# A change to a kernel

A Trainium2 kernel in raw Bass. Each change is traced through the code before it is run; then its result is given, and at the end why.

## The inputs

From the reference program:

~~~python
D_MODEL = 2048
BATCH = 1
SEQ = 256
DEPTH = 1
ATT_HEAD_DIM = 128
ATT_HEADS_PER_GROUP = 8
DILATION_GROUPS = ((128, 1), (512, 4), (2048, 16))
N_ATT_GROUPS = len(DILATION_GROUPS)
ATT_GROUP_WIDTH = ATT_HEADS_PER_GROUP * ATT_HEAD_DIM
ROPE_DIM = ATT_HEAD_DIM // 4
ROPE_THETA = 500000.0
ATT_BLOCK = 128
RET_HEADS = 8
RET_QK_DIM = D_MODEL // 16
RET_V_DIM = 2 * RET_QK_DIM
RET_CHUNK = 128
RET_ROT_BASE = 10000.0
N_EXPERT_GROUPS = 4
EXPERTS_PER_GROUP = 8
N_EXPERTS = N_EXPERT_GROUPS * EXPERTS_PER_GROUP
TOP_K = 2
EXPERT_HIDDEN = D_MODEL // 4
MOE_BLOCK = 128
ALPHA = (2.0 * DEPTH) ** 0.25
BETA = (8.0 * DEPTH) ** -0.25
LN_EPS = 1e-5
NEG_INF = -1e30
IN_SPLITS = (N_ATT_GROUPS * ATT_GROUP_WIDTH,) * 3 + (RET_HEADS * RET_QK_DIM,) * 2 + (RET_HEADS * RET_V_DIM,) * 2 + (D_MODEL,) * 2
IN_WIDTH = sum(IN_SPLITS)
kernel_name = "hybrid_dilated_attn_retention_hmoe_deepnorm"
_drawn_inputs = setup_inputs
def setup_inputs(seed: int = 0) -> dict:
    key = jax.random.key(seed)
    ks = jax.random.split(key, 17)
    f32 = jnp.float32
    L, D = DEPTH, D_MODEL
    nrm = lambda k, shape, scale: jax.random.normal(k, shape, f32) * scale
    return {
        "x": nrm(ks[0], (BATCH, SEQ, D), 1.0),
        "positions": jnp.broadcast_to(jnp.arange(SEQ, dtype=jnp.int32), (BATCH, SEQ)),
        "w_in": nrm(ks[1], (L, D, IN_WIDTH), D ** -0.5),
        "w_branch_attn": nrm(ks[2], (L, ATT_GROUP_WIDTH, D), ATT_GROUP_WIDTH ** -0.5),
        "w_branch_ret": nrm(ks[3], (L, RET_HEADS * RET_V_DIM, D), (RET_HEADS * RET_V_DIM) ** -0.5),
        "w_out": nrm(ks[4], (L, D, D), BETA * D ** -0.5),
        "ln1_scale": 1.0 + nrm(ks[5], (L, D), 0.02),
        "ln1_bias": nrm(ks[6], (L, D), 0.02),
        "w_group_router": nrm(ks[7], (L, D, N_EXPERT_GROUPS), D ** -0.5),
        "b_group_router": nrm(ks[8], (L, N_EXPERT_GROUPS), 0.01),
        "w_expert_router": nrm(ks[9], (L, N_EXPERT_GROUPS, D, EXPERTS_PER_GROUP), D ** -0.5),
        "b_expert_router": nrm(ks[10], (L, N_EXPERT_GROUPS, EXPERTS_PER_GROUP), 0.01),
        "w_expert_gate": nrm(ks[11], (L, N_EXPERTS, D, EXPERT_HIDDEN), D ** -0.5),
        "w_expert_up": nrm(ks[12], (L, N_EXPERTS, D, EXPERT_HIDDEN), D ** -0.5),
        "w_expert_down": nrm(ks[13], (L, N_EXPERTS, EXPERT_HIDDEN, D), BETA * EXPERT_HIDDEN ** -0.5),
        "ln2_scale": 1.0 + nrm(ks[14], (L, D), 0.02),
        "ln2_bias": nrm(ks[15], (L, D), 0.02),
    }
def setup_inputs(seed=0):
    import zlib
    import numpy as np
    out = dict(_drawn_inputs(seed))
    spreads = {}
    factors = {'b_group_router': 18.636, 'b_expert_router': 8.0, 'ln2_scale': 7.768, 'ln2_bias': 7.664}
    for name, (base, spread) in spreads.items():
        noise = np.random.default_rng([zlib.crc32(name.encode()), seed]).standard_normal(out[name].shape)
        drawn = base * np.exp(spread * noise) if base else spread * noise
        out[name] = __import__('jax').numpy.asarray(drawn.astype(out[name].dtype))
    for name, factor in factors.items():
        out[name] = (out[name] * factor).astype(out[name].dtype)
    return out
~~~

## The kernel

This version passes the check below. Parts that the changes do not touch are left out, as marked.

~~~python
import math
from contextlib import ExitStack
import numpy as np
import concourse.bass as bass
from concourse import mybir
F32 = mybir.dt.float32
F32R = mybir.dt.float32r
I32 = mybir.dt.int32
ALU = mybir.AluOpType
ACT = mybir.ActivationFunctionType
AX_X = mybir.AxisListType.X
P = 128
SEQ = 256
TOK = SEQ // P
D = 2048
KD = D // P
CH = 512
# ... lines 18 to 27 left out
NE, NGRP, EPG = 32, 4, 8
HID = 512
KH = HID // P
ROWS = 64
ASSIGN = SEQ * 2
MORE = ASSIGN // ROWS
ALPHA = 2.0 ** 0.25
# ... lines 35 to 54 left out
TPC = KD // KT
# ... lines 56 to 65 left out
READ = {c: TPC * c + TPC - 1 + LAG for c in range(NC)}
# ... lines 67 to 89 left out
KQ = 8
# ... lines 91 to 93 left out
QS = KD // KQ
X_BANKS = 6
X_AFTER = ((0,), (1,), (2, 3), (4, 5), (6, 7))
ANGLES_AT, TRIG_AT, TABLES_AT = (4, 5, 6), 7, 8
EARLY = {14: 2, 30: 0}
ROUTER_AT = (3, 4, 5, 6, 7, 8, 9)
WR_LOADS = 1 + NGRP + 2 * 2 + 2
Z_TURN = {10: 0, 18: 1, 26: 2}
# ... lines 102 to 108 stand in the diff
C_INV = C_ID + P
NI = ROT_A + ROT_R
C_FIRST = C_INV + NI
C_TRI = C_FIRST
C_QS = C_TRI + P
C_KS = C_QS + 2 * TOK * HH
C_MASK = C_KS + 2 * TOK * HH
C_END = C_MASK + KEYS
R_IOTA = 0
R_U = R_IOTA + ASSIGN
R_ONE = R_U + P
R_E = R_ONE + P
R_P = R_E + NE
R_ROW = R_P + 1
R_ID = R_ROW + 1
R_END = R_ID + P
def constants():
# ... lines 126 to 150 left out
    route[:, R_IOTA:R_IOTA + ASSIGN] = np.arange(ASSIGN)
# ... lines 152 to 155 left out
    route[:, R_ROW] = t % ROWS
    route[:, R_ID:R_ID + P] = np.eye(P)
    return first, route
def build(nc, x, positions, w_in, w_branch_attn, w_branch_ret, w_out, ln1_scale, ln1_bias,
# ... lines 160 to 168 left out
    XH = at("XH", 0, [KD, SEQ], F32R)
    XL = at("XL", 16, [KD, SEQ], F32R)
# ... lines 171 to 190 left out
    ON = at("ON", 203.2, [TOK, DH])
# ... lines 192 to 198 left out
    RS = at("RS", 206.85, [TOK])
    EPS = at("EPS", 207.75, [TOK])
    BST = at("BST", 206.9, [TOK, 6])
    MV = at("MV", 206.95, [TOK, 2])
# ... lines 203 to 216 left out
    MT = at("MT", 164, [KD, SEQ])
    MH = at("MH", 0, [KD, SEQ], F32R)
    ML = at("ML", 16, [KD, SEQ], F32R)
    Z = at("Z", 180, [TOK, D])
# ... lines 221 to 224 left out
    ZHL = at("ZHL", 4, [KD, 2, TOK, P], F32R)
    XT = at("XT", 0, [KD, ASSIGN + ROWS])
    RC = at("RC", 196, [R_END])
    WR = at("WR", 199.75, [KD, NGRP + NE])
    WST = at("WST", 188, [4, NGRP, 4 * EPG])
    WSG = at("WSG", 190, [4, 4 * NGRP])
    WRB = at("WRB", 190.25, [KD, NGRP + NE])
    LSN = at("LSN", 192.55, [2, KD])
    RCC = at("RCC", 192.7, [2, NGRP + NE])
    LSB = at("LSB", 202.05, [2, KD])
    BR_B = at("BR_B", 202.2, [NGRP + NE])
    SEL = at("SEL", 60, [TOK, ASSIGN], F32R)
    SELF = at("SELF", 48, [TOK, ASSIGN])
# ... lines 238 to 240 left out
    RSTD1 = at("RSTD1", 202.7, [TOK])
    NHF = at("NHF", 202.75, [TOK])
    NMR = at("NMR", 202.82, [TOK])
# ... lines 244 to 272 left out
    START = small("START", [NE])
# ... lines 274 to 277 left out
    XPOS = small("XPOS", [2, TOK])
    YPOS = small("YPOS", [2, TOK])
    BLK = at("BLK", 54.25, [TOK, NE])
    VAL = small("VAL", [4])
    ITAB = small("ITAB", [2 * MORE + 1 + NE], I32)
    XE = at("XE", 36, [KD, ROWS])
# ... lines 284 to 286 left out
    HT = at("HT", 46, [KH, ROWS])
    YH = at("YH", 48, [2 * CH], F32R)
    YL = at("YL", 52, [2 * CH], F32R)
    S1B = at("S1B", 64, [D])
    B1B = at("B1B", 72, [D])
    S2B = at("S2B", 64, [D])
    B2B = at("B2B", 72, [D])
    DIAG = at("DIAG", 56, [2, 2 * TOK, P])
# ... lines 295 to 297 left out
    YPR = at("YPR", 176, [2 * SEQ])
    WTR = at("WTR", 178, [2 * SEQ])
# ... lines 300 to 303 left out
    PBASE = at("PBASE", 200.3, [1])
    WROW = at("WROW", 200.4, [1])
    PS = ctx.enter_context(nc.psum_tensor("PS", [P, 8, CH], F32))
# ... lines 307 to 309 left out
    def sem(name):
        return ctx.enter_context(nc.semaphore(name))
    raw_landed = [sem(f"raw_landed{i}") for i in range(RING)]
    hi_done, lo_done, tile_used = sem("hi_done"), sem("lo_done"), sem("tile_used")
    sums_read = sem("sums_read")
    x_landed = [sem(f"x_landed{q}") for q in range(4)]
    warm_ready = sem("warm_ready")
    pos_landed, c_landed, m_landed = sem("pos_landed"), sem("c_landed"), sem("m_landed")
    x_turned, x_high, x_low, red_done, trig_done = (sem("x_turned"), sem("x_high"), sem("x_low"),
                                                    sem("red_done"), sem("trig_done"))
    nat_ready, rotated, g_used = sem("nat_ready"), sem("rotated"), sem("g_used")
    turned, turn_read = sem("turned"), sem("turn_read")
    scored, masked, exped = sem("scored"), sem("masked"), sem("exped")
    p_turned, pt_act, pt_dve, o_done, o_norm = (sem("p_turned"), sem("pt_act"), sem("pt_dve"),
                                                sem("o_done"), sem("o_norm"))
    r_scored, r_masked, r_done, r_stats, r_rstd, r_norm, r_turned, r_read = (
        sem("r_scored"), sem("r_masked"), sem("r_done"), sem("r_stats"), sem("r_rstd"),
        sem("r_norm"), sem("r_turned"), sem("r_read"))
    b_high, b_low, m_ready, m_turned, m_read = (sem("b_high"), sem("b_low"), sem("m_ready"),
                                                sem("m_turned"), sem("m_read"))
    y_read, xc_landed, z_done = sem("y_read"), sem("xc_landed"), sem("z_done")
    m_high, m_low = sem("m_high"), sem("m_low")
    rc_landed, wr_landed, ln_stats, ln_rstd, nmr_ready = (
        sem("rc_landed"), sem("wr_landed"), sem("ln_stats"), sem("ln_rstd"), sem("nmr_ready"))
    router_ready, cc_sums, cc_read, z3_done, zt_turned, zt_read, lg_sums = (
# ... lines 335 to 348 stand in the diff
        sem("xe_ready"), sem("tanh_done"), sem("h_ready"),
        sem("h_turned"), sem("ht_ready"))
    y_act, y_dve, g_ready, spread, added = (sem("y_act"), sem("y_dve"), sem("g_ready"),
                                            sem("spread"), sem("added"))
    s1_landed, s2_landed, scaled, c_stats, c_rstd, rows_done, stored = (
        sem("s1_landed"), sem("s2_landed"), sem("scaled"), sem("c_stats"), sem("c_rstd"),
        sem("rows_done"), sem("stored"))
    x_rows = x.rearrange("b (t p) d -> p (b t) d", p=P)
    out_rows = out.rearrange("b (t p) d -> p (b t) d", p=P)
    w_in_k = w_in.rearrange("l (k p) n -> p (l k) n", p=P)
    w_a_k = w_branch_attn.rearrange("l (k p) n -> p (l k) n", p=P)
    w_r_k = w_branch_ret.rearrange("l (k p) n -> p (l k) n", p=P)
    w_o_k = w_out.rearrange("l (k p) n -> p (l k) n", p=P)
    gate_w = w_expert_gate.rearrange("l e (j p k) h -> p (l e) j (k h)", p=P, k=KQ)
# ... lines 363 to 369 stand in the diff
        eng.wait_ge(lo_done, tile + 1)
        eng.dma_start(RAW[:, i % RING], src).then_inc(raw_landed[i % RING], 16)
    def split_high(act, tile, i, turn):
        act.wait_ge(raw_landed[i % RING], (turn + i // RING) * 16 + 16)
        act.wait_ge(tile_used, tile + 1)
        act.activation(WH[:, i % RING], RAW[:, i % RING], ACT.Copy).then_inc(hi_done, 1)
    def split_low(dve, tile, i):
        dve.wait_ge(hi_done, tile + 1)
        dve.tensor_tensor(WL[:, i % RING], RAW[:, i % RING], WH[:, i % RING].bitcast(F32),
                          ALU.subtract).then_inc(lo_done, 1)
    def multiply_tile(pe, tile, i, high, low, k0, bank, first, last):
        pe.wait_ge(lo_done, tile + RING + 1)
        for j in range(KT):
            for t in range(TOK):
                hs, ls = (s[:, k0 + j, t * P:(t + 1) * P] for s in (high, low))
                wh, wl = WH[:, i % RING, j], WL[:, i % RING, j]
                end = last and j == KT - 1
                pe.matmul(PS[:, bank + t], hs, wh, start=first and j == 0, stop=False)
                pe.matmul(PS[:, bank + t], hs, wl, start=False, stop=False)
                mm = pe.matmul(PS[:, bank + t], ls, wh, start=False, stop=end)
# ... lines 390 to 393 left out
    def _(sp):
# ... lines 395 to 398 left out
        for half in range(2):
            for c, (_, _, col, step) in enumerate(CHUNKS):
# ... lines 401 to 431 left out
        def load_router(m):
# ... lines 433 to 437 left out
            elif m <= NGRP:
# ... lines 439 to 441 left out
            else:
# ... lines 443 to 446 left out
                sp.dma_start(LSB[:, m - NGRP - 1].rearrange("p (j k) -> p j k", k=KQ),
                             v.rearrange("l (j p k) -> p (l j) k", p=P, k=KQ),
# ... lines 449 to 464 left out
        for n in range(OUT):
            j, i = divmod(n, TPC)
            load_tile(sp, T3 + n, n, w_o_k[:, KT * i:KT * i + KT, j * CH:(j + 1) * CH])
            if n == 12:
                sp.wait_ge(m_low, KD)
# ... lines 470 to 473 left out
            if n == 11:
                sp.wait_ge(m_turned, 8)
                sp.dma_start(RC[:], route_consts).then_inc(rc_landed, 16)
            if n in LATE:
                if n == 10:
                    sp.wait_ge(y_read, 8)
                load_slot(0, 0, LATE[n])
        sp.wait_ge(tile_used, T4 + RING)
        sp.dma_start(S1B[:], ln1_scale.broadcast_to((P, D))).then_inc(s1_landed, 16)
        sp.dma_start(B1B[:], ln1_bias.broadcast_to((P, D))).then_inc(s1_landed, 16)
        load_gate_up(1, 1)
        with sp.Fori(0, NE - 2) as i:
# ... lines 486 to 492 stand in the diff
        n_more = sp.value_load(ITAB[0:1, 2 * MORE:2 * MORE + 1], min_val=0, max_val=MORE)
        with sp.If(n_more > 0):
            with sp.Fori(0, MORE) as i:
                with sp.If(i < n_more):
                    sp.wait_ge(d_used, (NE + 1) * (UNITS - GU))
                    expert = sp.value_load(ITAB[0:1, bass.ds(i, 1)], min_val=0, max_val=NE - 1)
                    load_gate_up(i + NE, expert)
                    load_down(i + NE, expert)
        for n in range(2 * TOK):
            sp.wait_ge(rows_done, n + 1)
            t, c0 = n // 2, (n % 2) * 2 * CH
            sp.dma_start(out_rows[:, t, c0:c0 + 2 * CH], Z[:, t, c0:c0 + 2 * CH]).then_inc(stored, 16)
        sp.wait_ge(stored, 16 * 2 * TOK)
    @block.tensor
    def _(pe):
# ... lines 508 to 510 left out
        def keep_busy(bank, count, ones, zeros):
            for _ in range(count):
                pe.matmul(PS[:, bank], ones, zeros, start=True, stop=True)
        pe.wait_ge(warm_ready, 1)
        keep_busy(0, 3, SM[:, 0:P], SM[:, P:P + CH])
# ... lines 516 to 545 left out
        def att_turn(half, h):
            pe.wait_ge(exped, half * HH + h + 1)
            for n in range(9):
                bank, col = (S0, n) if n < 3 else (S1 + (n - 3) // 4, (n - 3) % 4)
                mm = pe.transpose(PS[:, bank, col * P:(col + 1) * P], SM[:, n * P:(n + 1) * P], ident)
            mm.then_inc(p_turned, 1)
        def att_values(half, h):
# ... lines 553 to 555 left out
            for t in range(TOK):
                terms = [(g, k) for g in range(NG) for k in range(t + 1)]
                for n, (g, k) in enumerate(terms):
# ... lines 559 to 604 left out
        for half in range(2):
            for p in range(TILES):
# ... lines 607 to 629 left out
                for n, (q, kind, a, t) in enumerate(TURNS):
# ... lines 631 to 639 left out
        for n in range(BR):
            j, a, i = branch_tile(n)
            if i == 0:
                if j:
                    pe.wait_ge(y_read, 2 * (j - 1) + (1 if a else 2))
                elif a:
# ... lines 646 to 658 left out
        rid = RC[:, R_ID:R_ID + P]
        NR = NGRP + NE
        def turn_z(j, t):
            for b in range(4):
                mm = pe.transpose(PS[:, 6 + t, b * P:(b + 1) * P],
                                  Z[:, t, j * CH:(j + 1) * CH].rearrange("p (c b) -> p b c", b=4)[:, b], rid)
# ... lines 665 to 671 left out
        for n in range(OUT):
# ... lines 673 to 698 left out
            if n == CC_AT:
                pe.wait_ge(zt_read, TOK)
                pe.matmul(PS[:, 6, 0:2 * NR], RC[:, R_ONE:R_ONE + P], RCC[:].rearrange("p m n -> p (m n)"),
# ... lines 702 to 704 left out
        upper, ones = RC[:, R_U:R_U + P], RC[:, R_ONE:R_ONE + P]
# ... lines 706 to 709 left out
            pe.wait_ge(zt_read, 3 * TOK + t + 1)
            logits_of(3, t)
        keep_busy(2, FILL, rid, RC[:, R_IOTA:R_IOTA + CH])
        pe.wait_ge(assigned, 1)
        pe.matmul(PS[:, 1, PL:PL + 2 * NE], upper, AC[:].rearrange("p t e -> p (t e)"), start=True, stop=False)
        pe.matmul(PS[:, 1, PL + NE:PL + 2 * NE], ones, AC[:, 0], start=False, stop=False)
        pe.matmul(PS[:, 1, PL:PL + 2 * NE], ones, CUM[:].rearrange("p t e -> p (t e)"), start=False,
                  stop=True).then_inc(placed, 1)
# ... lines 718 to 746 stand in the diff
            mm.then_inc(xt_sums, 1)
        def gate_up(item, q, rows, more=False):
            for m in range(2):
                pe.wait_ge(w_landed[2 * q + m], item * 16 + (32 if more and q == 0 else 16))
            for j in range(KQ):
                k = KQ * q + j
                for m in range(2):
                    mm = pe.matmul(PS[m * ROWS:(m + 1) * ROWS, 0], rows[:, k, 0:ROWS],
                                   W[:, 2 * q + m, j * HID:(j + 1) * HID], start=k == 0, stop=k == KD - 1)
            mm.then_inc(gu_used, 2)
        def turn_hidden(item):
            for b in range(KH):
                mm = pe.transpose(PS[:, 1, b * ROWS:(b + 1) * ROWS],
                                  HB[0:ROWS].rearrange("p (c b) -> p b c", b=KH)[:, b],
                                  RC[0:ROWS, R_ID:R_ID + ROWS])
            mm.then_inc(h_turned, 1)
        def turn_hidden_more(item):
            pe.wait_ge(h_ready, item + 1)
            for b in range(KH):
                mm = pe.matmul(PS[:, 1, b * ROWS:(b + 1) * ROWS],
                               HB[0:ROWS].rearrange("p (c b) -> p b c", b=KH)[:, b],
                               RC[0:ROWS, R_ID:R_ID + ROWS], start=True, stop=True)
            mm.then_inc(h_turned, 1)
        def down(item, blocks, first=False, last=False, more=False):
            slot = 0 if last else GU
            for b in blocks:
# ... lines 773 to 776 left out
                if b % KB2 == 0:
                    pe.wait_ge(w_landed[slot + b // KB2], item * 16 + (32 if last else 0 if more else 16))
                for n in range(2):
                    for m in range(2):
                        col = (b % KB2) * D + (2 * m + n) * CH
                        mm = pe.matmul(PS[m * ROWS:(m + 1) * ROWS, 2 + n], HT[:, b],
# ... lines 783 to 786 left out
        def spread_rows(item, t):
            if t == 0:
                pe.wait_ge(g_ready, item + 1)
            for n in range(2):
                pe.wait_ge(added, item * 4 + (2 * t + n + 1))
                for part, y, ready in ((0, YH, y_act), (1, YL, y_dve)):
                    if t == 0:
                        pe.wait_ge(ready, item * 2 + (n + 1))
                    for m in range(2):
                        mm = pe.matmul(PS[:, 4 + 2 * n + m], GS[m * ROWS:(m + 1) * ROWS, t * P:(t + 1) * P],
# ... lines 797 to 828 stand in the diff
            pe.wait_ge(h_ready, i + 2)
            pe.wait_ge(xe_ready, i + 3)
            gate_up(i + 2, 0, XE)
            turn_hidden(i + 1)
            spread_rows(i, 0)
            gate_up(i + 2, 1, XE)
            spread_rows(i, 1)
            down(i + 1, range(KH))
        pe.wait_ge(h_ready, NE)
        turn_hidden(NE - 1)
        down(NE - 1, (0, 1), last=True)
        spread_rows(NE - 2, 0)
        down(NE - 1, (2,), last=True)
        spread_rows(NE - 2, 1)
        down(NE - 1, (3,), last=True)
        for t in range(TOK):
            spread_rows(NE - 1, t)
        n_more = pe.value_load(ITAB[0:1, 2 * MORE:2 * MORE + 1], min_val=0, max_val=MORE)
        with pe.If(n_more > 0):
            with pe.Fori(0, MORE) as i:
                with pe.If(i < n_more):
                    pe.wait_ge(xe_ready, i + (NE + 1))
                    for q in range(QS):
                        gate_up(i + NE, q, XE, more=True)
# ... lines 853 to 857 left out
    def _(act):
# ... lines 859 to 861 left out
        def high_x(b):
            act.wait_ge(x_turned, b + 1)
            act.activation(XH[:, 2 * b:2 * b + 2].rearrange("p k n -> p (k n)"), PS[:, 2 + b % X_BANKS],
                           ACT.Copy).then_inc(x_high, 1)
        def read_chunk(half, c):
# ... lines 867 to 869 left out
            if c in NATS:
# ... lines 871 to 873 left out
                elif before:
                    act.wait_ge(g_used, half * len(GRS) + GRS.index(before[-1]) + 1)
                if kind == "gr":
                    act.activation(TH[:], src, ACT.Tanh, scale=0.5)
                act.activation(NAT[:], src, ACT.Copy).then_inc(nat_ready, 1)
            elif kind == "va":
                act.activation(VA[:, g], src, ACT.Copy).then_inc(sums_read, 1)
            elif kind == "vr":
                act.activation(VR[:, g], src, ACT.Copy).then_inc(sums_read, 1)
            else:
                dst = GT[:, half:half + 1, g // 2, :, (g % 2) * CH:(g % 2 + 1) * CH]
                act.activation(dst.rearrange("p o t n -> p (o t) n"), src, ACT.Tanh,
                               scale=0.5).then_inc(sums_read, 1)
        def read_turn(half, n, kind, a, t):
# ... lines 888 to 896 left out
            act.activation(dst, src, ACT.Copy).then_inc(turn_read, 1)
        def att_exp(half, h):
            act.wait_ge(masked, half * HH + h + 1)
            act.activation(SM[:, 0:NG * P], SM[:, 0:NG * P], ACT.Exp, bias=NM[:, 0:1],
                           accum_out=SUM[:, 0:1])
            act.activation(SM[:, NG * P:KEYS], SM[:, NG * P:KEYS], ACT.Exp, bias=NM[:, 1:2],
                           accum_out=SUM[:, 1:2]).then_inc(exped, 1)
        def att_pt(half, h):
            act.wait_ge(p_turned, half * HH + h + 1)
            act.activation(PT[:, NG * P:KEYS], PS[:, S1:S2 + 1].rearrange("p b n -> p (b n)")[:, 0:NG * SEQ],
                           ACT.Copy).then_inc(pt_act, 1)
        def ret_read(half, h):
            act.wait_ge(r_turned, half * HH + h + 1)
            act.activation(RT[:, half * 2 * HH + 2 * h:half * 2 * HH + 2 * h + 2].rearrange("p f n -> p (f n)"), PS[:, S2],
                           ACT.Copy).then_inc(r_read, 1)
        def branch_high(q):
            for k in (2 * q, 2 * q + 1):
                high, src = (OH[:, k], OT[:, k]) if k < HEADS else (RH[:, k - HEADS], RT[:, k - HEADS])
                act.activation(high, src, ACT.Copy).then_inc(b_high, 1)
        for half in range(2):
            for p in range(TILES):
# ... lines 918 to 931 left out
                for n, (q, kind, a, t) in enumerate(TURNS):
# ... lines 933 to 944 left out
        def read_merged(j, t):
            act.wait_ge(m_turned, TOK * j + t + 1)
            act.activation(MT[:, 4 * j:4 * j + 4, t * P:(t + 1) * P],
                           PS[:, S0 + t].rearrange("p (b n) -> p b n", b=4),
                           ACT.Copy, scale=0.5).then_inc(m_read, 1)
        def merged_high(q):
            for k in (2 * q, 2 * q + 1):
                act.activation(MH[:, k], MT[:, k], ACT.Copy).then_inc(m_high, 1)
# ... lines 953 to 966 left out
        for n in range(OUT):
# ... lines 968 to 973 left out
                merged_high(M_PAIRS[n])
            if n in Z_COPY:
                act.wait_ge(zt_turned, TOK * (Z_COPY[n] + 1))
                if Z_COPY[n]:
                    act.wait_ge(lg_sums, TOK * Z_COPY[n])
                for t in range(TOK):
                    act.activation(ZTJ[t][:], PS[:, 6 + t], ACT.Copy).then_inc(zt_read, 1)
        for t in range(TOK):
# ... lines 982 to 993 stand in the diff
        act.activation(V2[:], V2[:], ACT.Exp).then_inc(v_exp, 1)
        def hidden_tanh(item):
# ... lines 996 to 1009 stand in the diff
                           ACT.Copy).then_inc(ht_ready, 1)
        def y_high(item):
            act.wait_ge(d_used, (item + 2) * (UNITS - GU))
            act.wait_ge(w_ready, item + 1)
            for n in range(2):
                act.activation(YH[:, n * CH:(n + 1) * CH], PS[:, 2 + n], ACT.Copy,
                               scale=WROW[:, 0:1]).then_inc(y_act, 1)
        with act.Fori(0, NE - 1) as i:
            hidden_copy(i)
            hidden_tanh(i + 1)
# ... lines 1020 to 1022 left out
        n_more = act.value_load(ITAB[0:1, 2 * MORE:2 * MORE + 1], min_val=0, max_val=MORE)
        with act.If(n_more > 0):
            with act.Fori(0, MORE) as i:
                with act.If(i < n_more):
                    hidden_tanh(i + NE)
# ... lines 1028 to 1030 left out
    def _(dve):
        dve.memset(SM[:, 0:P + CH], 0.0).then_inc(warm_ready, 1)
        def angles(part):
            if part == 0:
# ... lines 1035 to 1045 left out
            c2 = float(np.float32(math.floor((2 * math.pi - c1) * 2 ** 21) / 2 ** 21))
            c3 = 2 * math.pi - c1 - c2
            if part == 1:
                whole = 1.5 * 2.0 ** 23
                dve.tensor_scalar(TURN[:], TURN[:], whole, whole, ALU.add, ALU.subtract)
# ... lines 1051 to 1055 left out
            if part == 2:
# ... lines 1057 to 1070 left out
        def low_x(b):
            dve.wait_ge(x_high, b + 1)
            dve.tensor_tensor(XL[:, 2 * b:2 * b + 2].rearrange("p k n -> p (k n)"), PS[:, 2 + b % X_BANKS],
                              XH[:, 2 * b:2 * b + 2].rearrange("p k n -> p (k n)").bitcast(F32),
                              ALU.subtract).then_inc(x_low, 1)
        def rotate(half, c):
# ... lines 1077 to 1081 left out
            def rows(tab, a, b):
                return tab[:, :, None, a:b].broadcast_to((P, TOK, HH, b - a))
            dve.tensor_tensor(tmp[:, :, :, 0:n], nat[:, :, :, n:2 * n], rows(sin, 0, n), ALU.mult)
            dve.tensor_tensor(tmp[:, :, :, n:2 * n], nat[:, :, :, 0:n], rows(sin, n, 2 * n), ALU.mult)
            dve.drain()
            dve.tensor_tensor(nat[:, :, :, 0:2 * n], nat[:, :, :, 0:2 * n], rows(cos, 0, 2 * n), ALU.mult)
            dve.drain()
            last = dve.tensor_tensor(nat[:, :, :, 0:2 * n], nat[:, :, :, 0:2 * n], tmp[:, :, :, 0:2 * n],
                                     ALU.add)
            if kind in ("qa", "ka"):
                last.then_inc(rotated, 1)
# ... lines 1093 to 1105 left out
        def att_mask(half, h):
# ... lines 1107 to 1110 left out
            for t, (a, b, src) in enumerate((
# ... lines 1112 to 1121 left out
        def att_norm(half, h):
            dve.wait_ge(o_done, half * HH + h + 1)
            for t in range(TOK):
                last = dve.tensor_scalar(ON[:, t], PS[:, S0, t * P:(t + 1) * P], RS[:, t:t + 1], None, ALU.mult)
            last.then_inc(o_norm, 1)
# ... lines 1127 to 1132 left out
        def ret_norm(half, h):
# ... lines 1134 to 1137 left out
            for t in range(TOK):
                last = dve.bn_aggr(MV[:, t], BST[:, t])
            last.then_inc(r_stats, 1)
            dve.wait_ge(r_rstd, half * HH + h + 1)
            for t in range(TOK):
                dve.tensor_scalar(RN[:, t], PS[:, S1, t * RV:(t + 1) * RV], MV[:, t, 0:1], RSTD[:, t:t + 1],
                                  ALU.subtract, ALU.mult)
# ... lines 1145 to 1148 left out
        def branch_low(q):
            for k in (2 * q, 2 * q + 1):
# ... lines 1151 to 1153 left out
                dve.tensor_tensor(low, src, high.bitcast(F32), ALU.subtract).then_inc(b_low, 1)
# ... lines 1155 to 1206 left out
        def router_weights(m):
            if m == 0:
                dve.wait_ge(wr_landed, 16 * WR_LOADS)
                raw = WSG[:].rearrange("p j (b g) -> p (j b) g", b=4)
                for w, v in ((WR, 0), (WRB, 1)):
                    dve.tensor_tensor(w[:, :, 0:NGRP], raw, LSN[:, v, :, None].broadcast_to((P, KD, NGRP)), ALU.mult)
            elif m <= 4:
                ks = slice(4 * (m - 1), 4 * m)
                raw = WST[:, m - 1].rearrange("p g (b e) -> p b g e", b=4)
                for w, v in ((WR, 0), (WRB, 1)):
                    dve.tensor_tensor(w[:, ks, NGRP:NR].rearrange("p b (g e) -> p b g e", g=NGRP), raw,
                                      LSN[:, v, ks, None, None].broadcast_to((P, 4, NGRP, EPG)), ALU.mult)
# ... lines 1219 to 1229 left out
        def residual(j):
# ... lines 1231 to 1234 left out
            dve.scalar_tensor_tensor(Z[:, :, j * CH:(j + 1) * CH], XC[:], ALPHA,
                                     PS[:, out_pair(j):out_pair(j) + 2], ALU.mult, ALU.add).then_inc(z_done, 1)
            dve.drain()
            for t in range(TOK):
                dve.bn_stats(BS1[:, t, j], Z[:, t, j * CH:(j + 1) * CH])
        def merged_low(q):
            for k in (2 * q, 2 * q + 1):
                dve.wait_ge(m_high, k + 1)
                dve.tensor_tensor(ML[:, k], MT[:, k], MH[:, k].bitcast(F32), ALU.subtract).then_inc(m_low, 1)
# ... lines 1244 to 1258 left out
        for t in range(TOK):
            dve.scalar_tensor_tensor(Z[:, t, 3 * CH:D], XC[:, t], ALPHA, PS[:, out_pair(3) + t], ALU.mult,
# ... lines 1261 to 1263 left out
        for t in range(TOK):
            dve.bn_stats(BS1[:, t, 3], Z[:, t, 3 * CH:D])
        dve.drain()
        for t in range(TOK):
            last = dve.bn_aggr(MV1[:, t], BS1[:, t].rearrange("p j s -> p (j s)"))
        last.then_inc(ln_stats, 1)
        dve.wait_ge(ln_rstd, 1)
        dve.scalar_tensor_tensor(NMR[:], MV1[:, :, 0], -1.0, RSTD1[:], ALU.mult, ALU.mult).then_inc(nmr_ready, 1)
        dve.drain()
        for t in range(TOK):
            dve.scalar_tensor_tensor(LOGB[:, t], CC[:, 0], NMR[:, t:t + 1], CC[:, 1], ALU.mult, ALU.add)
        dve.drain()
        for t in range(TOK):
            dve.wait_ge(lg_sums, 3 * TOK + t + 1)
            dve.scalar_tensor_tensor(LOG[:, t], PS[:, 4 + t, 0:NR], RSTD1[:, t:t + 1], LOGB[:, t], ALU.mult, ALU.add)
# ... lines 1279 to 1281 left out
        def row(c0, n):
            return RC[:, c0:c0 + n][:, None, :].broadcast_to((P, TOK, n))
        def first_max(vals, n, top, index, tmp):
# ... lines 1285 to 1288 left out
            dve.scalar_tensor_tensor(tmp, tmp, float(n), row(R_E, n), ALU.mult, ALU.add)
# ... lines 1290 to 1293 left out
        dve.tensor_tensor(GOH[:], row(R_E, NGRP), over(GIX, NGRP), ALU.not_equal)
        dve.tensor_tensor(G4[:], LOG[:, :, 0:NGRP], over(GMX, NGRP), ALU.subtract).then_inc(g_max, 1)
# ... lines 1296 to 1303 left out
        dve.tensor_tensor(A[:, 0], row(R_E, NE), over(IX[:, 0], NE), ALU.is_equal)
        dve.tensor_tensor(LATER[:, 0], row(R_E, NE), over(IX[:, 0], NE), ALU.is_gt)
# ... lines 1306 to 1308 left out
        first_max(E32B[:], NE, V2[:], IX[:, 1], T32[:])
        dve.tensor_tensor(A[:, 1], row(R_E, NE), over(IX[:, 1], NE), ALU.is_equal)
        dve.tensor_tensor(LATER[:, 1], row(R_E, NE), over(IX[:, 1], NE), ALU.is_gt)
        dve.tensor_tensor(V2[:], V2[:], V1[:], ALU.subtract).then_inc(v_diff, 1)
        dve.drain()
        dve.tensor_tensor(AC[:], A[:, 0], A[:, 1], ALU.add)
        dve.tensor_tensor(LATER[:, 0], LATER[:, 0], LATER[:, 1], ALU.add)
        dve.drain()
# ... lines 1317 to 1326 stand in the diff
            dve.drain()
            dve.tensor_reduce(dst[:].rearrange("p n t -> p (n t)"),
                              PICK[:].rearrange("p n t e -> p (n t) e"), AX_X, ALU.add)
            dve.drain()
# ... lines 1331 to 1349 stand in the diff
        dve.tensor_scalar(WT[:, 0], V2[:], 1.0, None, ALU.add)
        dve.drain()
        dve.tensor_tensor(WT[:, 0], WT[:, 0], GSUM[:], ALU.mult)
        dve.drain()
        dve.reciprocal(WT[:, 0], WT[:, 0])
        dve.drain()
        dve.tensor_tensor(WT[:, 1], WT[:, 0], V2[:], ALU.mult)
        dve.drain()
# ... lines 1358 to 1372 left out
        dve.tensor_tensor(RANK[:], places, over_tiles(START), ALU.subtract)
        dve.tensor_scalar(NOV[:], NS[:], float(ROWS), None, ALU.is_gt)
        dve.drain()
        for b in range(2, SEQ // ROWS):
            dve.scalar_tensor_tensor(NOV[:], NS[:], float(b * ROWS), NOV[:], ALU.is_gt, ALU.add)
# ... lines 1378 to 1380 left out
        dve.tensor_scalar(BLK[:], RANK[:], float(ROWS), None, ALU.is_ge)
        dve.tensor_scalar(PA[:], OVS[:], float(NE - 1), None, ALU.add)
        dve.drain()
        dve.tensor_tensor(PA[:], PA[:], RC[:, R_E:R_E + NE], ALU.subtract)
# ... lines 1385 to 1387 left out
        dve.tensor_tensor(BLK[:], BLK[:], row(R_E, NE), ALU.add)
        dve.drain()
        dve.scalar_tensor_tensor(BLK[:], BLK[:], float(ROWS), RANK[:], ALU.mult, ALU.add)
        dve.drain()
        pick(YPOS, BLK[:])
        ident = RC[:, R_ID:R_ID + P]
        for f, v in enumerate((YPOS, WT)):
            for n in range(2):
                for t in range(TOK):
                    last = dve.tensor_scalar(DIAG[:, f, TOK * n + t], ident, v[:, n, t:t + 1], None, ALU.mult)
        last.then_inc(diag_ready, 1)
        pidx = RC[:, R_P:R_P + 1]
# ... lines 1400 to 1404 left out
        dve.tensor_tensor(PB[:], PA[:], RC[:, R_E:R_E + NE], ALU.mult)
        dve.drain()
        dve.tensor_reduce(VAL[:, 0:1], PB[:], AX_X, ALU.add)
        dve.drain()
        dve.tensor_scalar(PB[:], OVS[:], pidx, -1.0, ALU.subtract, ALU.add)
        dve.drain()
        dve.scalar_tensor_tensor(PB[:], PB[:], -float(ROWS), START[:], ALU.mult, ALU.add)
        dve.drain()
        dve.tensor_tensor(PB[:], PB[:], PA[:], ALU.mult)
# ... lines 1414 to 1426 stand in the diff
            dve.drain()
            dve.scalar_tensor_tensor(HB[0:ROWS], SG[0:ROWS], 0.5, PS[ROWS:2 * ROWS, 0], ALU.mult,
                                     ALU.mult).then_inc(h_ready, 1)
        def row_weights(item):
            dve.drain()
            dve.tensor_scalar(PBASE[:], PBASE[:], float(ROWS), None, ALU.add)
            dve.drain()
            dve.tensor_scalar(HIT[:].rearrange("p n t -> p (n t)"), YPR[:], PBASE[:, 0:1], None, ALU.is_equal)
            dve.drain()
            dve.tensor_tensor(HITW[:].rearrange("p n t -> p (n t)"), HIT[:].rearrange("p n t -> p (n t)"),
                              WTR[:], ALU.mult)
# ... lines 1438 to 1442 left out
        def y_low(item):
            for n in range(2):
                dve.wait_ge(y_act, item * 2 + (n + 1))
                dve.scalar_tensor_tensor(YL[:, n * CH:(n + 1) * CH], PS[:, 2 + n], WROW[:, 0:1],
                                         YH[:, n * CH:(n + 1) * CH].bitcast(F32), ALU.mult,
                                         ALU.subtract).then_inc(y_dve, 1)
        def add_rows(item, t):
            for n in range(2):
                dve.wait_ge(spread, item * 4 + (2 * t + n + 1))
                z = Z[:, t].rearrange("p (m n c) -> p n m c", m=2, n=2)[:, n]
                dve.tensor_tensor(z, PS[:, 4 + 2 * n:6 + 2 * n], z, ALU.add).then_inc(added, 1)
        def row_stats(t):
            dve.drain()
            for j in range(4):
                dve.bn_stats(BS2[:, t, j], Z[:, t, j * CH:(j + 1) * CH])
            dve.drain()
# ... lines 1459 to 1464 stand in the diff
        with dve.Fori(0, NE - 2) as i:
            y_low(i)
            add_rows(i, 0)
            hidden(i + 2)
            row_weights(i + 1)
            add_rows(i, 1)
            row_tokens(i + 1)
        y_low(NE - 2)
# ... lines 1473 to 1480 left out
        n_more = dve.value_load(ITAB[0:1, 2 * MORE:2 * MORE + 1], min_val=0, max_val=MORE)
        with dve.If(n_more > 0):
            with dve.Fori(0, MORE) as i:
# ... lines 1484 to 1493 left out
        for t in range(TOK):
            for h in range(2):
                cols = slice(h * 2 * CH, (h + 1) * 2 * CH)
                dve.scalar_tensor_tensor(Z[:, t, cols], Z[:, t, cols], MV2[:, t, 0:1], S2B[:, cols],
                                         ALU.subtract, ALU.mult)
# ... lines 1499 to 1501 left out
            for h in range(2):
                cols = slice(h * 2 * CH, (h + 1) * 2 * CH)
                dve.scalar_tensor_tensor(Z[:, t, cols], Z[:, t, cols], RSTD2[:, t:t + 1], B2B[:, cols],
                                         ALU.mult, ALU.add).then_inc(rows_done, 1)
    @block.gpsimd
    def _(pool):
        pool.memset(EPS[:], LN_EPS)
        pool.drain()
        def rstd(var, tmp, dst, half_neg, wait, value, done):
            pool.wait_ge(wait, value)
            pool.tensor_tensor(tmp, var, EPS[:, 0:tmp.shape[1]], ALU.add)
            pool.drain()
            pool.tensor_tensor(dst, tmp, half_neg, ALU.pow).then_inc(done, 1)
        for half in range(2):
            for h in range(HH):
                rstd(MV[:, :, 1], VE[:], RSTD[:], HALFN[:], r_stats, half * HH + h + 1, r_rstd)
# ... lines 1518 to 1548 stand in the diff
                with pool.If(i < n_more):
                    row = pool.value_load(ITAB[0:1, bass.ds(i + MORE, 1)], min_val=0, max_val=ASSIGN)
                    pool.wait_ge(gu_used, i * GU + (NE + 1) * GU)
                    take(i + NE, row)
            pool.wait_ge(c_stats, 2 * TOK)
        for t in range(TOK):
            rstd(MV2[:, t:t + 1, 1], VE2[:, t:t + 1], RSTD2[:, t:t + 1], NHF[:, t:t + 1], c_stats, t + 1, c_rstd)
    ctx.close()
_INS = ["x", "positions", "w_in", "w_branch_attn", "w_branch_ret", "w_out", "ln1_scale", "ln1_bias",
# ... lines 1558 to 1575 left out
~~~

## The check

Each version is built for the chip and then run in the instruction-level simulator with its race detector on. The run must end, and the outputs must be finite and agree with the reference within bounds. A version can fail by a data race, a semaphore race, a deadlock, NaN or inf, wrong values, a read of memory that it has not written, or a refusal by the build. The simulator fills memory that was never written with NaN and refuses most reads of bytes that still belong to an earlier tile.

## Change 1, to the kernel above

~~~diff
--- before.py
+++ after.py
@@ -102,7 +102,7 @@
 Z_COPY = {n + 2: j for n, j in Z_TURN.items()}
 Z_LOGIT = {n + 4: j for n, j in Z_TURN.items()}
 CC_AT = 16
-FILL = 6
+FILL, FILL_SORT = 7, 5
 LATE = {10: 1, 13: 3, 16: 4, 19: 5}
 KEYS = NG * P + NG * SEQ
 C_ID = 0
@@ -335,14 +335,13 @@
         sem("router_ready"), sem("cc_sums"), sem("cc_read"), sem("z3_done"), sem("zt_turned"), sem("zt_read"),
         sem("lg_sums"))
     z_high, z_norm, z_low = sem("z_high"), sem("z_norm"), sem("z_low")
-    placed, counts_read, diag_ready, row_sums, row_read = (sem("placed"), sem("counts_read"),
-                                                           sem("diag_ready"), sem("row_sums"),
-                                                           sem("row_read"))
+    placed, counts_read, diag_ready, row_sums = (sem("placed"), sem("counts_read"), sem("diag_ready"),
+                                                 sem("row_sums"))
     g_max, g_exp, v_diff, v_exp, assigned, counted, val_ready, row_done, table_ready = (
         sem("g_max"), sem("g_exp"), sem("v_diff"), sem("v_exp"), sem("assigned"), sem("counted"),
         sem("val_ready"), sem("row_done"), sem("table_ready"))
-    sel_ready, xt_sums, xt_stored, pad_done = sem("sel_ready"), sem("xt_sums"), sem("xt_stored"), sem("pad_done")
-    xe_sums, xe_stored = sem("xe_sums"), sem("xe_stored")
+    sel_ready, xt_sums, xt_stored = sem("sel_ready"), sem("xt_sums"), sem("xt_stored")
+    starts_ready = sem("starts_ready")
     w_landed = [sem(f"w_landed{c}") for c in range(UNITS)]
     gu_used, d_used, w_ready = sem("gu_used"), sem("d_used"), sem("w_ready")
     xe_ready, tanh_done, h_ready, h_turned, ht_ready = (
@@ -363,7 +362,7 @@
     up_w = w_expert_up.rearrange("l e (j p k) h -> p (l e) j (k h)", p=P, k=KQ)
     down_w = w_expert_down.rearrange("l e (p u b) d -> p (l e) u (b d)", u=UNITS - GU, b=KB2)
     def by_place(row):
-        return row.rearrange("p (j c k) -> p j k c", j=QS, k=KQ)
+        return row.rearrange("p (c k) -> p k c", k=KQ)
     def turn_index(kind, a, t=0):
         return next(n for n, (_, kd, b, u) in enumerate(TURNS) if (kd, b, u) == (kind, a, t))
     def load_tile(eng, tile, i, src):
@@ -486,7 +485,7 @@
             load_gate_up(i + 2, i + 2)
             load_down(i + 1, i + 1)
         load_last_down(NE - 1)
-        sp.wait_ge(scaled, TOK)
+        sp.wait_ge(scaled, 1)
         sp.dma_start(S2B[:], ln2_scale.broadcast_to((P, D))).then_inc(s2_landed, 16)
         sp.dma_start(B2B[:], ln2_bias.broadcast_to((P, D))).then_inc(s2_landed, 16)
         sp.wait_ge(table_ready, 1)
@@ -718,29 +717,18 @@
         pe.matmul(PS[:, 7, PST:PST + NE], ones, CUM[:, 0], start=True, stop=True)
         pe.matmul(PS[:, 7, PNS:PNS + NE], ones, AC[:, 0], start=True, stop=False)
         pe.matmul(PS[:, 7, PNS:PNS + NE], ones, AC[:, 1], start=False, stop=True).then_inc(counted, 1)
-        def gather_first(k):
-            bank = 2 + k % 6
-            if k >= 6:
-                pe.wait_ge(xe_stored, k - 5)
-            elif bank == 7:
-                pe.wait_ge(counts_read, 1)
-            for t in range(TOK):
-                if k == 0:
-                    pe.wait_ge(sel_ready, t + 1)
-                    pe.wait_ge(z_low, TOK)
-                for part in range(2):
-                    mm = pe.matmul(PS[:, bank, 0:ROWS], ZHL[:, k, part, t], SEL[:, t, 0:ROWS],
-                                   start=t == 0 and part == 0, stop=t == 1 and part == 1)
-            mm.then_inc(xe_sums, 1)
+        keep_busy(2, FILL_SORT, rid, RC[:, R_IOTA:R_IOTA + CH])
         def sort_rows(k):
             bank = 2 + k % 6
             if k >= 6:
                 pe.wait_ge(xt_stored, k - 5)
-            else:
-                pe.wait_ge(xe_stored, KD)
+            elif bank == 7:
+                pe.wait_ge(counts_read, 1)
+            if k % KQ == 0:
+                pe.wait_ge(z_low, TOK * (k // KQ + 1))
             for t in range(TOK):
                 if k == 0:
-                    pe.wait_ge(sel_ready, TOK + t + 1)
+                    pe.wait_ge(sel_ready, t + 1)
                 for part in range(2):
                     mm = pe.matmul(PS[:, bank], ZHL[:, k, part, t], SEL[:, t],
                                    start=t == 0 and part == 0, stop=t == 1 and part == 1)
@@ -797,32 +785,24 @@
                                        y[m * ROWS:(m + 1) * ROWS, n * CH:(n + 1) * CH],
                                        start=part == 0, stop=part == 1)
                 mm.then_inc(spread, 1)
-        for k in range(KD):
-            gather_first(k)
         for q in range(QS):
-            pe.wait_ge(xe_stored, KQ * (q + 1))
-            gate_up(0, q, XE)
-        for c in range(8):
-            sort_rows(2 * c)
-            sort_rows(2 * c + 1)
-            if c in (0, 1):
-                pe.wait_ge(diag_ready, 1)
-                if c:
-                    pe.wait_ge(row_read, 1)
-                pe.matmul(PS[:, 1], ones, DIAG[:, c].rearrange("p a n -> p (a n)"), start=True,
-                          stop=True).then_inc(row_sums, 1)
-            if c == 2:
-                pe.wait_ge(row_read, 2)
-                pe.wait_ge(val_ready, 1)
-                pe.matmul(PS[0:1, 1, 0:MORE], VAL[:, 0:1], rid[:, 0:MORE], start=True, stop=True)
-                pe.matmul(PS[0:1, 1, MORE:2 * MORE], VAL[:, 1:2], rid[:, 0:MORE], start=True, stop=True)
-                pe.matmul(PS[0:1, 1, 2 * MORE:2 * MORE + 1], VAL[:, 2:3], rid[:, 0:1], start=True,
-                          stop=True).then_inc(row_done, 1)
-        pe.wait_ge(table_ready, 1)
+            for k in range(KQ * q, KQ * q + KQ):
+                sort_rows(k)
+            pe.wait_ge(xt_stored, KQ * (q + 1))
+            gate_up(0, q, XT)
         pe.wait_ge(h_ready, 1)
         pe.wait_ge(xe_ready, 2)
         gate_up(1, 0, XE)
         turn_hidden(0)
+        pe.wait_ge(diag_ready, 1)
+        for f in range(2):
+            pe.matmul(PS[:, 4 + f], ones, DIAG[:, f].rearrange("p a n -> p (a n)"), start=True,
+                      stop=True).then_inc(row_sums, 1)
+        pe.wait_ge(val_ready, 1)
+        pe.matmul(PS[0:1, 6, 0:MORE], VAL[:, 0:1], rid[:, 0:MORE], start=True, stop=True)
+        pe.matmul(PS[0:1, 6, MORE:2 * MORE], VAL[:, 1:2], rid[:, 0:MORE], start=True, stop=True)
+        pe.matmul(PS[0:1, 6, 2 * MORE:2 * MORE + 1], VAL[:, 2:3], rid[:, 0:1], start=True,
+                  stop=True).then_inc(row_done, 1)
         gate_up(1, 1, XE)
         down(0, range(KH), first=True)
         with pe.Fori(0, NE - 2) as i:
@@ -982,12 +962,14 @@
             act.wait_ge(zt_turned, 3 * TOK + t + 1)
             act.activation(ZT3[:, t], PS[:, 6 + t], ACT.Copy).then_inc(zt_read, 1)
         act.wait_ge(nmr_ready, 1)
-        for t in range(TOK):
-            act.activation(Z[:, t], Z[:, t], ACT.Identity, bias=NMR[:, t:t + 1],
-                           scale=RSTD1[:, t:t + 1]).then_inc(z_norm, 1)
-            act.wait_ge(z_norm, t + 1)
-            act.activation(ZHL[:, :, 0, t].rearrange("p (j k) c -> p j k c", j=QS), by_place(Z[:, t]),
-                           ACT.Copy).then_inc(z_high, 1)
+        for j in range(QS):
+            cols = slice(j * KQ * P, (j + 1) * KQ * P)
+            for t in range(TOK):
+                act.activation(Z[:, t, cols], Z[:, t, cols], ACT.Identity, bias=NMR[:, t:t + 1],
+                               scale=RSTD1[:, t:t + 1]).then_inc(z_norm, 1)
+                act.wait_ge(z_norm, TOK * j + t + 1)
+                act.activation(ZHL[:, KQ * j:KQ * j + KQ, 0, t], by_place(Z[:, t, cols]),
+                               ACT.Copy).then_inc(z_high, 1)
         act.wait_ge(g_max, 1)
         act.activation(G4[:], G4[:], ACT.Exp).then_inc(g_exp, 1)
         act.wait_ge(v_diff, 1)
@@ -996,14 +978,10 @@
             act.wait_ge(gu_used, item * GU + 2 * GU)
             act.activation(TG[0:ROWS], PS[0:ROWS, 0], ACT.Tanh, scale=0.5).then_inc(tanh_done, 1)
         for k in range(KD):
-            act.wait_ge(xe_sums, k + 1)
-            act.activation(XE[:, k], PS[:, 2 + k % 6, 0:ROWS], ACT.Identity, bias=LSB[:, 1, k:k + 1],
-                           scale=LSB[:, 0, k:k + 1]).then_inc(xe_stored, 1)
-        hidden_tanh(0)
-        for k in range(KD):
             act.wait_ge(xt_sums, k + 1)
             act.activation(XT[:, k, 0:ASSIGN], PS[:, 2 + k % 6], ACT.Identity, bias=LSB[:, 1, k:k + 1],
                            scale=LSB[:, 0, k:k + 1]).then_inc(xt_stored, 1)
+        hidden_tanh(0)
         def hidden_copy(item):
             act.wait_ge(h_turned, item + 1)
             act.activation(HT[:].rearrange("p b n -> p (b n)"), PS[:, 1, 0:KH * ROWS],
@@ -1317,10 +1295,13 @@
         for t in range(TOK):
             last = dve.tensor_tensor(CUM[:, t], LATER[:, 0, 0], LATER[:, 0, 1], ALU.add)
         last.then_inc(assigned, 1)
-        dve.wait_ge(z_high, 2)
-        dve.tensor_tensor(ZHL[:, :, 1, 1].rearrange("p (j k) c -> p j k c", j=QS), by_place(Z[:, 1]),
-                          ZHL[:, :, 0, 1].rearrange("p (j k) c -> p j k c", j=QS).bitcast(F32),
-                          ALU.subtract).then_inc(z_low, 1)
+        def low_half(j):
+            ks, cols = slice(KQ * j, KQ * j + KQ), slice(j * KQ * P, (j + 1) * KQ * P)
+            for t in range(TOK):
+                dve.wait_ge(z_high, TOK * j + t + 1)
+                dve.tensor_tensor(ZHL[:, ks, 1, t], by_place(Z[:, t, cols]), ZHL[:, ks, 0, t].bitcast(F32),
+                                  ALU.subtract).then_inc(z_low, 1)
+        low_half(0)
         def pick(dst, src):
             for n in range(2):
                 dve.tensor_tensor(PICK[:, n], src, A[:, n], ALU.mult)
@@ -1331,19 +1312,25 @@
         dve.wait_ge(placed, 1)
         places = PS[:, 1, PL:PL + TOK * NE].rearrange("p (t e) -> p t e", t=TOK)
         pick(XPOS, places)
-        def select(cols):
-            iota = RC[:, R_IOTA + cols.start:R_IOTA + cols.stop]
-            for t in range(TOK):
-                dve.tensor_scalar(SELF[:, t, cols], iota, XPOS[:, 0, t:t + 1], None, ALU.is_equal)
-            dve.drain()
-            for t in range(TOK):
-                dve.scalar_tensor_tensor(SEL[:, t, cols], iota, XPOS[:, 1, t:t + 1], SELF[:, t, cols], ALU.is_equal,
-                                         ALU.add).then_inc(sel_ready, 1)
-        select(slice(0, ROWS))
+        for t in range(TOK):
+            dve.tensor_scalar(SELF[:, t], RC[:, R_IOTA:R_IOTA + ASSIGN], XPOS[:, 0, t:t + 1], None, ALU.is_equal)
+            dve.drain()
+            dve.scalar_tensor_tensor(SEL[:, t], RC[:, R_IOTA:R_IOTA + ASSIGN], XPOS[:, 1, t:t + 1],
+                                     SELF[:, t], ALU.is_equal, ALU.add).then_inc(sel_ready, 1)
         dve.wait_ge(counted, 1)
         dve.tensor_copy(START[:], PS[:, 7, PST:PST + NE])
         dve.tensor_copy(NS[:], PS[:, 7, PNS:PNS + NE]).then_inc(counts_read, 1)
-        select(slice(ROWS, ASSIGN))
+        low_half(1)
+        dve.tensor_copy(ITAB[0:1, 2 * MORE + 1:2 * MORE + 1 + NE], START[0:1]).then_inc(starts_ready, 1)
+        dve.wait_ge(s1_landed, 32)
+        dve.drain()
+        for t in range(TOK):
+            dve.scalar_tensor_tensor(Z[:, t], Z[:, t], ALPHA, S1B[:], ALU.mult, ALU.mult)
+        dve.drain()
+        for t in range(TOK):
+            last = dve.scalar_tensor_tensor(Z[:, t], B1B[:], ALPHA, Z[:, t], ALU.mult, ALU.add)
+        last.then_inc(scaled, 1)
+        dve.drain()
         dve.wait_ge(g_exp, 1)
         dve.tensor_reduce(GSUM[:], G4[:], AX_X, ALU.add)
         dve.wait_ge(v_exp, 1)
@@ -1414,13 +1401,6 @@
         dve.drain()
         dve.tensor_reduce(VAL[:, 1:2], PB[:], AX_X, ALU.add)
         dve.tensor_reduce(VAL[:, 2:3], NOV[:], AX_X, ALU.add).then_inc(val_ready, 1)
-        for f, rows in enumerate((YPR, WTR)):
-            dve.wait_ge(row_sums, f + 1)
-            dve.tensor_copy(rows[:], PS[:, 1]).then_inc(row_read, 1)
-        dve.wait_ge(row_done, 1)
-        dve.tensor_copy(ITAB[0:1, 0:2 * MORE + 1], PS[0:1, 1, 0:2 * MORE + 1])
-        dve.tensor_copy(ITAB[0:1, 2 * MORE + 1:2 * MORE + 1 + NE], START[0:1]).then_inc(table_ready, 1)
-        dve.tensor_scalar(PBASE[:], RC[:, R_ROW:R_ROW + 1], float(-ROWS), None, ALU.add)
         def hidden(item):
             dve.wait_ge(tanh_done, item + 1)
             dve.scalar_tensor_tensor(SG[0:ROWS], TG[0:ROWS], 1.0, PS[0:ROWS, 0], ALU.add, ALU.mult)
@@ -1459,6 +1439,12 @@
             dve.bn_aggr(MV2[:, t], BS2[:, t].rearrange("p j s -> p (j s)")).then_inc(c_stats, 1)
         dve.sem_inc(added, 2)
         hidden(0)
+        for f, rows in enumerate((YPR, WTR)):
+            dve.wait_ge(row_sums, f + 1)
+            dve.tensor_copy(rows[:], PS[:, 4 + f])
+        dve.wait_ge(row_done, 1)
+        dve.tensor_copy(ITAB[0:1, 0:2 * MORE + 1], PS[0:1, 6, 0:2 * MORE + 1]).then_inc(table_ready, 1)
+        dve.tensor_scalar(PBASE[:], RC[:, R_ROW:R_ROW + 1], float(-ROWS), None, ALU.add)
         hidden(1)
         row_weights(0)
         row_tokens(0)
@@ -1518,31 +1504,18 @@
         rstd(MV1[:, :, 1], VE1[:], RSTD1[:], NHF[:], ln_stats, 1, ln_rstd)
         def take(item, row):
             pool.tensor_copy(XE[:], XT[:, :, bass.ds(row, ROWS)]).then_inc(xe_ready, 1)
-        pool.wait_ge(z_high, 1)
-        pool.tensor_tensor(ZHL[:, :, 1, 0].rearrange("p (j k) c -> p j k c", j=QS), by_place(Z[:, 0]),
-                           ZHL[:, :, 0, 0].rearrange("p (j k) c -> p j k c", j=QS).bitcast(F32),
-                           ALU.subtract).then_inc(z_low, 1)
-        pool.wait_ge(s1_landed, 32)
-        for v in (S1B, B1B):
-            pool.tensor_scalar(v[:], v[:], ALPHA, None, ALU.mult)
-        pool.wait_ge(z_low, 2)
-        pool.drain()
-        for t in range(TOK):
-            pool.tensor_tensor(Z[:, t], Z[:, t], S1B[:], ALU.mult)
-        pool.drain()
-        for t in range(TOK):
-            pool.tensor_tensor(Z[:, t], Z[:, t], B1B[:], ALU.add).then_inc(scaled, 1)
         for q in range(4):
             pool.wait_ge(xt_sums, 4 * (q + 1))
             pool.memset(XT[:, 4 * q:4 * q + 4, ASSIGN:ASSIGN + ROWS], 0.0)
         pool.drain()
-        pool.wait_ge(table_ready, 1)
+        pool.wait_ge(starts_ready, 1)
         pool.wait_ge(xt_stored, KD)
         pool.sem_inc(xe_ready, 1)
         with pool.Fori(1, NE) as e:
             row = pool.value_load(ITAB[0:1, bass.ds(e + (2 * MORE + 1), 1)], min_val=0, max_val=ASSIGN)
             pool.wait_ge(gu_used, e * GU + GU)
             take(e, row)
+        pool.wait_ge(table_ready, 1)
         n_more = pool.value_load(ITAB[0:1, 2 * MORE:2 * MORE + 1], min_val=0, max_val=MORE)
         with pool.If(n_more > 0):
             with pool.Fori(0, MORE) as i:
~~~

### Trace

1. Hunks in order.
- `FILL, FILL_SORT = 7, 5`: filler counts for bank 2.
- Semaphores `row_read`, `pad_done`, `xe_sums`, `xe_stored` go; `starts_ready` comes.
- `by_place` drops its `j` axis.
- SP waits for `scaled` at 1.
- PE: `gather_first` goes, `sort_rows` takes its waits, `gate_up(0, q, XT)` writes bank 0, and the row sums and table move to banks 4, 5 and 6.
- ACT: Z is normalised and ZHL's high part written in two column halves; the XE gather goes.
- DVE: `low_half`, full-width SEL, an early ITAB tail copy, Z scaling; YPR, WTR and the table head now come after `hidden(0)`.
- Pool: ZHL low and Z scaling go; it waits `starts_ready`, and `table_ready` later.

2. Shapes. `Z[:, t, cols]` has 1024 columns; "p (c k) -> p k c" with k=8 gives [128, 8, 128], and `ZHL[:, ks, 1, t]` is [128, 8, 128]. For j=1, `cols` is 1024:2048 and `ks` is 8:16. Legal, and the same mapping as the old four-axis view.

3. Does XT overwrite unread ZHL? XT block k starts at byte 2304k and its sorted part ends at 2304k+2048. ZHL block k starts at 4096+2048k. For k=0 the end is 2048, below ZHL. For k=7 the end is 18176, below ZHL block 8 at 20480, so the second half may still be being written. For k=15 the end is 36608, inside block 15, which the sums of k=15 have read, since ACT waits `xt_sums, k + 1`. The pads of quarter q end at 2304(4q+4), never above 4096+2048(4q+4), and wait for `xt_sums, 4 * (q + 1)`. DVE's reads and writes of ZHL precede `z_low`, which PE waits for at 2 (k=0) and 4 (k=8). Closed.

4. `z_high` and `z_low` counts. ACT raises `z_high` 1, 2 for j=0 and 3, 4 for j=1, and waits `z_norm` at the same numbers between its own write and read of Z. DVE waits `TOK * j + t + 1`, that is 1, 2, 3, 4. ACT does all four before `act.wait_ge(g_max, 1)`, and DVE raises `g_max` and `v_diff` before `low_half(0)`. No cycle.

5. PSUM banks in the sort. k=0..5 use banks 2..7. Bank 7 holds the counts until `counts_read`, and k=5 waits for it through `elif bank == 7`. Banks 4 and 5 held logits, read by DVE before `assigned`, which PE waited for. From k=6 the wait is `xt_stored, k - 5`: k=6 waits for 1, k=15 for 10. Bank 0 accumulates gate and up for q=0, then q=1, with start only at k=0; the sorts between touch other banks, and `first_mm` clears only its own bank. Closed.

6. Expert 0 reads `XT[:, k, 0:ROWS]` after `xt_stored` 8 and then 16. Its start row is 0, so these are the rows that the old gather produced, with the same `LSB` scale and bias. The counter: `xe_ready` gets 1 from `sem_inc`, and `take(1)` makes 2 after `gu_used` reaches 2*GU. PE waits for 2 before `gate_up(1, 0, XE)`. Pool's needs come from DVE's `starts_ready` and ACT's `xt_stored`, both upstream. No deadlock here.

7. Moved table sums. PE writes banks 4, 5 and 6 after `xt_stored` 16 was waited in `gate_up(0, 1, XT)`'s prelude, so ACT's reads are over. Bank 1 still held `places` for RANK; `turn_hidden(0)` writes to that bank only after `h_ready` 1, which follows RANK on DVE. Could `spread_rows(0, 0)` overwrite banks 4 to 6 before DVE copies them, given `dve.sem_inc(added, 2)` earlier? It first waits `g_ready` 1, from `row_tokens(0)`, after the copies and after the drain that opens `row_weights`. Closed. Nor is there a cycle: PE issues row sums and table before `gate_up(1, 1)`, which `hidden(1)` needs, and DVE waits for them between `hidden(0)` and `hidden(1)`.

8. ITAB readers. PE lost its `table_ready` wait, but its `value_load` comes after `spread_rows`, behind `g_ready`. SP and Pool wait `table_ready`. Pool's loop reads entries 18 to 48, which `starts_ready` announces; the head copy writes 0 to 16, disjoint.

9. Z scaling on DVE. Z*ALPHA*S1B, then B1B*ALPHA+Z, equals the old result. A `dve.drain()` stands before the first write (after the reads in `low_half`), between the two loops, and after. ACT's Z reads are behind `z_high` 4. SP's `scaled` 1 sits on the last instruction, after both reads of S1B and B1B. `s1_landed` 32 comes from two DMAs that SP issues without needing this code. Closed.

10. The early ITAB copy on DVE reads START. Who writes it? `dve.tensor_copy(START[:], PS[:, 7, PST:PST + NE])`, then the NS copy, then `low_half(1)`: two waits on `z_high` and two `tensor_tensor`. Then `dve.tensor_copy(ITAB[0:1, ...], START[0:1]).then_inc(starts_ready, 1)`. Is there an order between the write and the read of START? The nearest drain follows the ITAB copy, after `s1_landed`. `counts_read` is on the NS copy, and DVE never waits for it. `z_high` 3 and 4 come from ACT, which waits for nothing after the START write before raising them, so no chain returns through them.

11. Does queue order suffice? The Trainium skill's VectorE page says the pipeline drain does not make a same-engine read-after-write safe, and that the compiler treats one as needing a semaphore. It also reports that one intervening DVE op removed the stale read in measurement, and two long ones intervene here, so a stale value is improbable. The ordering itself, though, is absent. The old code had the drain of `select` and many later ones between the START write and this copy; the move took them away. Other printed producer-consumer pairs on DVE carry a drain, such as SELF to SEL and S1B's product to B1B's sum, or a wait.

12. Remaining: SEL per t has its drain after SELF. `PBASE` is followed by `hidden(1)` and the drain opening `row_weights`. YPR and WTR are read after that drain too. Whether left-out lines name a removed semaphore cannot be seen.

13. Weighing: buffer overlaps, banks and counters close. One access lacks an order on every schedule: START written and then read on DVE with neither drain nor semaphore between. The values would likely be right, so the expected failure is the race detector's report on START. The doubt is whether the detector accepts the two intervening instructions as order.

Verdict before the run: it fails with a data race (chance of passing: 36 in 100).

### Result

The version failed with a data race.

~~~text
RaceCondition: Single-core race (core 0)
READ(START_148) without proper synchronization with prior op WRITE(START_148) which is DVE instruction #769, but this READ is only synchronized with DVE instructions through #767.
Prior Instruction I-10550 : DVE TensorCopy wait:S[counted]>=1 out=[dt.float32@START_148_set:[[32, 128], [1, 32]]] in=[dt.float32@PS_set+3584:[[4096, 128], [1, 32]]] 
Current Instruction I-10556 : DVE TensorCopy out=[dt.int32@ITAB_157_set+17:[[49, 1], [1, 32]]] in=[dt.float32@START_148_set:[[32, 1], [1, 32]]]  update:S[starts_ready]++1
~~~

## Trying a fix

Step 10 found this fault: DVE #769, waiting on `counted`, writes START_148, and I-10556 reads it for `starts_ready`, ordered only through #767. A `dve.drain()` after `low_half(1)` supplies the order; the drain after `s1_landed` comes too late. No other printed pair shows the slip.

~~~diff
--- before.py
+++ after.py
@@ -1322,4 +1322,5 @@
         dve.tensor_copy(NS[:], PS[:, 7, PNS:PNS + NE]).then_inc(counts_read, 1)
         low_half(1)
+        dve.drain()
         dve.tensor_copy(ITAB[0:1, 2 * MORE + 1:2 * MORE + 1 + NE], START[0:1]).then_inc(starts_ready, 1)
         dve.wait_ge(s1_landed, 32)
~~~

The drain puts the START write before the ITAB copy that reads it, as later drains do for the other START readers. It changes no semaphore count and no address, and DVE work before it depends on nothing that comes after, so no deadlock arises. The remaining risk is a second fault hidden by this stop, chiefly among the moved table sums, the XT and ZHL overlap and left-out lines; steps 3 to 9 close the printed ones. Chance of passing: 82 in 100.

The patched version passed the check.

The patched version passes, so the added order satisfies the check; it was not run on a chip. `dve.drain()` cures the fault and keeps the early ITAB copy. The drain could also stand before `low_half(1)`, where the drain after `s1_landed` would still separate its reads of Z from the Z scaling.

## Why change 1 failed

The race detector decides the case: a DVE read needs an ordering with the DVE write of its input. Before the change, the drain inside `select(slice(ROWS, ASSIGN))` and many later drains stood between these two copies. The Trainium skill's VectorE page agrees that such a read is not safe by itself, but reports that one intervening DVE op removed the stale read when measured. Three stand here, so harm on a chip is unclear.

The trace in hindsight. Steps 10 and 11 decided it. The wait that step 7 places in "`gate_up(0, 1, XT)`'s prelude" is `pe.wait_ge(xt_stored, KQ * (q + 1))`, which stands just before that call and has the value 16 for q=1, so its argument holds. Step 13's "the two intervening instructions" is a miscount, for it omits the NS copy: three instructions lie between. The doubt whether the detector takes intervening instructions as order is settled: it does not. No second fault was named, and the patched version's pass fits the closed steps.

To carry over. When a DVE instruction is moved earlier, list the drains it used to stand behind and check that a drain, or a wait for a semaphore that tells of the write's completion, still lies between it and the DVE write of its input; other DVE instructions in between do not count as order for the race detector.
